# A change to a kernel

A Trainium2 kernel in Tile. Each change is traced through the code before it is run; then its result is given, and at the end why.

## The inputs

From the reference program:

~~~python
D_MODEL = 2048
BATCH = 1
SEQ = 256
DEPTH = 1
GLA_WIDTH = D_MODEL // 2
ATT_WIDTH = D_MODEL - GLA_WIDTH
MIX_WIDTH = GLA_WIDTH + ATT_WIDTH
GLA_HEADS = 4
GLA_DV = GLA_WIDTH // GLA_HEADS
GLA_DK = GLA_DV // 2
GLA_QK = GLA_HEADS * GLA_DK
GLA_GATE_RANK = 16
GLA_GATE_TAU = 16.0
GLA_CHUNK = 64
ATT_HD = 128
ATT_HEADS = ATT_WIDTH // ATT_HD
DIL_CONFIGS = ((128, 1), (512, 4), (2048, 16))
ATT_BLOCK = 128
ROPE_THETA = 10000.0
D_FF = 5632
FFN_RESIDUAL_WEIGHT = 0.5
EPS = 1e-6
IN_SIZES = (GLA_QK, GLA_QK, GLA_WIDTH, GLA_GATE_RANK, GLA_WIDTH, ATT_WIDTH, ATT_WIDTH, ATT_WIDTH)
D_IN = sum(IN_SIZES)
kernel_name = "hymba_gla_dilated_macaron_layer"
_drawn_inputs = setup_inputs
def setup_inputs(seed: int = 0) -> dict:
    key = jax.random.key(seed)
    ks = jax.random.split(key, 20)
    f32 = jnp.float32
    def w(k_, shape, fan_in):
        return jax.random.normal(k_, shape, f32) * (fan_in ** -0.5)
    def gain(k_, n):
        return 1.0 + 0.02 * jax.random.normal(k_, (DEPTH, n), f32)
    return {
        "x": jax.random.normal(ks[0], (BATCH, SEQ, D_MODEL), f32),
        "ffn1_norm": gain(ks[1], D_MODEL),
        "ffn1_w_gate": w(ks[2], (DEPTH, D_MODEL, D_FF), D_MODEL),
        "ffn1_w_up": w(ks[3], (DEPTH, D_MODEL, D_FF), D_MODEL),
        "ffn1_w_down": w(ks[4], (DEPTH, D_FF, D_MODEL), D_FF),
        "mix_norm": gain(ks[5], D_MODEL),
        "w_in": w(ks[6], (DEPTH, D_MODEL, D_IN), D_MODEL),
        "gla_gate_up": w(ks[7], (DEPTH, GLA_GATE_RANK, GLA_QK), GLA_GATE_RANK),
        "gla_gate_bias": 0.1 * jax.random.normal(ks[8], (DEPTH, GLA_QK), f32),
        "gla_out_norm": gain(ks[9], GLA_DV),
        "att_q_norm": gain(ks[10], ATT_HD),
        "att_k_norm": gain(ks[11], ATT_HD),
        "w_out": w(ks[12], (DEPTH, MIX_WIDTH, D_MODEL), MIX_WIDTH),
        "ffn2_norm": gain(ks[13], D_MODEL),
        "ffn2_w_gate": w(ks[14], (DEPTH, D_MODEL, D_FF), D_MODEL),
        "ffn2_w_up": w(ks[15], (DEPTH, D_MODEL, D_FF), D_MODEL),
        "ffn2_w_down": w(ks[16], (DEPTH, D_FF, D_MODEL), D_FF),
    }
def setup_inputs(seed=0):
    import zlib
    import numpy as np
    out = dict(_drawn_inputs(seed))
    spreads = {}
    factors = {'ffn1_norm': 5.268,
     'mix_norm': 3.346,
     'gla_gate_bias': 3.629,
     'gla_out_norm': 7.094,
     'att_q_norm': 8.0,
     'att_k_norm': 8.0,
     'ffn2_norm': 7.601}
    for name, (base, spread) in spreads.items():
        noise = np.random.default_rng([zlib.crc32(name.encode()), seed]).standard_normal(out[name].shape)
        drawn = base * np.exp(spread * noise) if base else spread * noise
        out[name] = __import__('jax').numpy.asarray(drawn.astype(out[name].dtype))
    for name, factor in factors.items():
        out[name] = (out[name] * factor).astype(out[name].dtype)
    return out
~~~

## The kernel

This version passes the check below.

~~~python
import concourse.bass as bass
import concourse.tile as tile
from concourse import mybir
F32 = mybir.dt.float32
F32R = mybir.dt.float32r
U32 = mybir.dt.uint32
AF = mybir.ActivationFunctionType
ALU = mybir.AluOpType
AX = mybir.AxisListType
P = 128
S = 256
D = 2048
FF = 5632
KT = D // P
FT = FF // P
NT = S // P
EPS = 1e-6
WBUF = 4
WARM = 7
GH, GDK, GDV, RANK = 4, 128, 256, 16
AH, HD = 8, 128
C_QG, C_KG, C_VG, C_GL, C_RG, C_QA, C_KA, C_VA = 0, 512, 1024, 2048, 2064, 3088, 4112, 5136
def layer_kernel(tc, x, ffn1_norm, ffn1_w_gate, ffn1_w_up, ffn1_w_down, mix_norm, w_in,
                 gla_gate_up, gla_gate_bias, gla_out_norm, att_q_norm, att_k_norm, w_out,
                 ffn2_norm, ffn2_w_gate, ffn2_w_up, ffn2_w_down, c_sq, c_rope, c_mask, out):
    nc = tc.nc
    x, out = x[0], out[0]
    PSUM = bass.MemoryType.PSUM
    from contextlib import ExitStack
    with ExitStack() as es:
        cst = es.enter_context(tc.tile_pool(name="cst", bufs=1))
        wp = es.enter_context(tc.tile_pool(name="wp", bufs=2))
        pacc = es.enter_context(tc.tile_pool(name="pacc", bufs=6, space=PSUM))
        ptp = es.enter_context(tc.tile_pool(name="ptp", bufs=2, space=PSUM))
        def acc_bank():
            return pacc.tile([P, 512], F32, name="acc", tag="acc")
        def t512(name):
            return cst.tile([P, 512], F32, name=name, tag="t512", bufs=4)
        def tp_bank():
            return ptp.tile([P, 512], F32, name="tp", tag="tp")
        xs = cst.tile([P, NT, D], F32, name="xs")
        hh = cst.tile([P, KT, S], F32R, name="hh")
        hl = cst.tile([P, KT, S], F32R, name="hl")
        ident = cst.tile([P, P], F32, name="ident")
        graw = cst.tile([KT, 3, P], F32, name="graw")
        gT = cst.tile([P, 3 * KT], F32, name="gT")
        mhalf = cst.tile([P, 8], F32, name="mhalf")
        ss = cst.tile([P, NT, 4], F32, name="ss")
        ssum = cst.tile([P, NT], F32, name="ssum")
        rt = cst.tile([P, NT], F32, name="rt")
        rq = cst.tile([P, NT], F32, name="rq")
        junk = cst.tile([P, 512], F32, name="junk")
        def load_x(c):
            for t in range(NT):
                eng = nc.scalar if t else nc.sync
                eng.dma_start(xs[:, t, c * 512:(c + 1) * 512], x[t * P:(t + 1) * P, c * 512:(c + 1) * 512])
        nc.vector.memset(mhalf, -0.5)
        warm = t512("warm")
        nc.vector.memset(warm, 0.0)
        wb = tp_bank()
        for _ in range(WARM):
            nc.tensor.matmul(wb[:, :P], lhsT=warm[:, :P], rhs=warm[:, :P], start=True, stop=True)
        nc.scalar.activation(junk[:, 0:8], mhalf, AF.Silu)
        load_x(0)
        nc.sync.dma_start(ident, c_sq[:, 0:P])
        def transpose(dst, src):
            n = src.shape[0]
            nc.tensor.transpose(dst, src, ident[:n, :n])
        def load_gain(i, g):
            rows = graw[:, i, :]
            nc.scalar.dma_start(rows, g[0].rearrange("(k p) -> k p", p=P))
            b = tp_bank()
            transpose(b[:, :KT], rows)
            nc.vector.tensor_copy(gT[:, i * KT:(i + 1) * KT], b[:, :KT])
        load_gain(0, ffn1_norm)
        def split(dst_h, dst_l, src):
            nc.scalar.activation(dst_h, src, AF.Copy)
            nc.vector.tensor_sub(dst_l, src, dst_h.bitcast(F32))
        def norm_block(t, c, gi):
            b = tp_bank()
            for j in range(4):
                transpose(b[:, j * P:(j + 1) * P], xs[:, t, (4 * c + j) * P:(4 * c + j + 1) * P])
            hf = t512("hf").rearrange("p (j q) -> p j q", j=4)
            g = gT[:, gi * KT + 4 * c:gi * KT + 4 * c + 4].unsqueeze(2).to_broadcast([P, 4, P])
            nc.vector.tensor_mul(hf, b.rearrange("p (j q) -> p j q", j=4), g)
            split(hh[:, 4 * c:4 * c + 4, t * P:(t + 1) * P], hl[:, 4 * c:4 * c + 4, t * P:(t + 1) * P], hf)
        def stat_block(t, c):
            nc.scalar.activation(junk, xs[:, t, c * 512:(c + 1) * 512], AF.Square, accum_out=ss[:, t, c:c + 1])
        def rsqrt(dst, src):
            nc.gpsimd.tensor_tensor(dst, src, mhalf[:, :src.shape[-1]], op=ALU.pow)
        def norm_finish(t):
            nc.vector.tensor_reduce(ssum[:, t:t + 1], ss[:, t, :], axis=AX.X, op=ALU.add)
            nc.vector.tensor_scalar(ssum[:, t:t + 1], ssum[:, t:t + 1], 1.0 / D, EPS, op0=ALU.mult, op1=ALU.add)
            rsqrt(rt[:, t:t + 1], ssum[:, t:t + 1])
        def pair_jobs(srcs, rows):
            return [(srcs, k, i % 2) for i, k in enumerate(rows)]
        def pair(w, c0):
            return [(w, c0), (w, c0 + 512)]
        KIN, KFF = range(KT), range(FT)
        KOUT = list(range(8, KT)) + list(range(8))
        jobs = []
        for wg, wu, wd in ((ffn1_w_gate[0], ffn1_w_up[0], ffn1_w_down[0]), (ffn2_w_gate[0], ffn2_w_up[0], ffn2_w_down[0])):
            for b in range(FF // 512):
                jobs += pair_jobs([(wg, b * 512), (wu, b * 512)], KIN)
            for c in (0, 1024):
                jobs += pair_jobs(pair(wd, c), KFF)
            if wg.tensor.name == ffn1_w_gate.tensor.name:
                for c in (C_QA, C_KA, C_VA):
                    jobs += pair_jobs(pair(w_in[0], c), KIN)
                jobs += ["low"]
                for c in (C_QG, C_VG, C_RG):
                    jobs += pair_jobs(pair(w_in[0], c), KIN)
                for c in (0, 1024):
                    jobs += pair_jobs(pair(w_out[0], c), KOUT)
        AHEAD = 2
        ready = []
        raws = [None]
        started = []
        def wtile(name):
            return wp.tile([P, 2, 512], F32R, name=name, tag=name, bufs=WBUF)
        def prepare():
            if not jobs:
                return
            job = jobs.pop(0)
            if job == "low":
                raw = wp.tile([P, KT, P], F32, name="raw", tag="raw", bufs=3)
                nc.sync.dma_start(raw, w_in[0, :, C_GL:C_GL + P].rearrange("(k p) f -> p k f", p=P))
                got = []
                for i in range(2):
                    wh, wl = (wtile(n).rearrange("p j f -> p (j f)").rearrange("p (k f) -> p k f", f=P) for n in ("wh", "wl"))
                    split(wh, wl, raw[:, 8 * i:8 * i + 8, :])
                    got.append((wh, wl))
                ready.extend(got)
                return
            srcs, k, i = job
            if i == 0:
                raw = raws[0] = wp.tile([P, 2, 2, 512], F32, name="raw", tag="raw", bufs=3)
                (w0, c0), (w1, c1) = srcs
                rows = slice(k * P, (k + 2) * P)
                if not started:
                    started.append(True)
                    for kk in range(2):
                        for j, (w, c) in enumerate(srcs):
                            nc.sync.dma_start(raw[:, kk, j, :], w[(k + kk) * P:(k + kk + 1) * P, c:c + 512])
                elif w0 is w1:
                    nc.sync.dma_start(raw.rearrange("p k j f -> p k (j f)"),
                                      w0[rows, c0:c0 + 1024].rearrange("(k p) f -> p k f", p=P))
                else:
                    for j, (w, c) in enumerate(srcs):
                        nc.sync.dma_start(raw[:, :, j, :], w[rows, c:c + 512].rearrange("(k p) f -> p k f", p=P))
            wh, wl = wtile("wh"), wtile("wl")
            split(wh, wl, raws[0][:, i])
            ready.append((wh, wl))
        def weights():
            while jobs and len(ready) <= AHEAD:
                prepare()
            return ready.pop(0)
        def products(ps, t, acts, ws, first, last, js=((0, 1),)):
            for jj in js:
                for i, ((ah, al, k), (wh, wl)) in enumerate(zip(acts, ws)):
                    sh = ah[:, k, t * P:(t + 1) * P]
                    sl = al[:, k, t * P:(t + 1) * P]
                    for j in jj:
                        nc.tensor.matmul(ps[j], lhsT=sh, rhs=wh[:, j, :], start=first and i == 0, stop=False)
                    for j in jj:
                        nc.tensor.matmul(ps[j], lhsT=sh, rhs=wl[:, j, :], start=False, stop=False)
                    for j in jj:
                        nc.tensor.matmul(ps[j], lhsT=sl, rhs=wh[:, j, :], start=False, stop=last and i == len(ws) - 1)
        later = []
        def run_later(n):
            for _ in range(min(n, len(later))):
                later.pop(0)()
        def column_pair(acts, evac, span=28, due=None, extra=None, final=False):
            ps = [None] * NT
            n = len(acts)
            total = done = 0
            i = 0
            while i < n:
                if i == due:
                    done += len(later)
                    run_later(len(later))
                if extra and i in extra:
                    extra[i]()
                g = WBUF if final and i == n - WBUF else 1
                ws = [weights() for _ in range(g)]
                for t in range(NT):
                    step = 2 * i + t
                    total = max(total, done + len(later))
                    go = max(-(-total * min(step + 1, span) // span) - done, 0)
                    done += min(go, len(later))
                    run_later(go)
                    if i == 0:
                        ps[t] = [acc_bank(), acc_bank()]
                    last = i + g == n
                    products(ps[t], t, acts[i:i + g], ws, i == 0, last, ((0,), (1,)) if g > 1 else ((0, 1),))
                    if last:
                        evac(t, ps[t])
                i += g
        hacts = [(hh, hl, k) for k in range(KT)]
        def ffn(name, done, extra=None, final=False):
            with tc.tile_pool(name=name, bufs=1, reuse_waits="tile") as fp:
                uh = fp.tile([P, FT, S], F32R, name="uh")
                ul = fp.tile([P, FT, S], F32R, name="ul")
                for b in range(FF // 512):
                    def evac(t, ps, b=b):
                        sg, u = t512("sg"), t512("u")
                        nc.scalar.activation(sg, ps[0], AF.Silu, scale=rt[:, t:t + 1])
                        nc.vector.scalar_tensor_tensor(u, ps[1], rt[:, t:t + 1], sg, op0=ALU.mult, op1=ALU.mult)
                        tb = tp_bank()
                        for j in range(4):
                            transpose(tb[:, j * P:(j + 1) * P], u[:, j * P:(j + 1) * P])
                        split(uh[:, 4 * b:4 * b + 4, t * P:(t + 1) * P], ul[:, 4 * b:4 * b + 4, t * P:(t + 1) * P],
                              tb.rearrange("p (j q) -> p j q", j=4))
                    if b:
                        column_pair(hacts, evac)
                    else:
                        column_pair(hacts, evac, span=16, due=14 if extra else 8, extra=extra)
                for cp in range(2):
                    def evac(t, ps, cp=cp):
                        for j in range(2):
                            c = 2 * cp + j
                            blk = xs[:, t, c * 512:(c + 1) * 512]
                            nc.vector.scalar_tensor_tensor(blk, ps[j], 0.5, blk, op0=ALU.mult, op1=ALU.add)
                            done(t, c, blk)
                    column_pair([(uh, ul, k) for k in range(FT)], evac, final=final and cp == 1)
        def first(c):
            if c < 3:
                load_x(c + 1)
            for t in range(NT):
                norm_block(t, c, 0)
                later.append(lambda t=t: stat_block(t, c))
                if c == 3:
                    later.append(lambda t=t: norm_finish(t))
            if c in (2, 3):
                load_gain(c - 1, (mix_norm, ffn2_norm)[c - 2])
        def renorm(t, c, gi):
            later.append(lambda: norm_block(t, c, gi))
            later.append(lambda: stat_block(t, c))
            if c == 3:
                later.append(lambda: norm_finish(t))
        ffn("ffn1", lambda t, c, blk: renorm(t, c, 1), {4 * c: (lambda c=c: first(c)) for c in range(4)})
        with tc.tile_pool(name="mix", bufs=1, reuse_waits="tile") as mp:
            oah = mp.tile([P, AH, S], F32R, name="oah")
            oal = mp.tile([P, AH, S], F32R, name="oal")
            tabs = mp.tile([P, 4, NT, P], F32, name="tabs", tag="tabs")
            bm = mp.tile([P, 3 * P], F32, name="bm")
            csq = mp.tile([P, 3, P], F32, name="csq")
            gup = mp.tile([RANK, 512], F32, name="gup")
            gon = mp.tile([P, GDV], F32, name="gon")
            dec = mp.tile([P, NT, 8], F32, name="dec")
            def big(name, dt=F32):
                return mp.tile([P, 2048], dt, name=name, tag="big", bufs=4)
            def small(name):
                return mp.tile([P, 8], F32, name=name, tag="small", bufs=8)
            gq = mp.tile([P, 2 * P], F32, name="gq", tag="sc", bufs=6)
            rope = mp.tile([P, 2 * P], F32, name="rope", tag="sc", bufs=6)
            rv = rope.rearrange("p (t f) -> p t f", t=NT)
            ld = nc.gpsimd.dma_start
            ld(rv, c_rope.rearrange("(t p) f -> p t f", p=P))
            ld(gq[:, 0:P], att_q_norm[0:1, :].to_broadcast([P, HD]))
            ld(gq[:, P:2 * P], att_k_norm[0:1, :].to_broadcast([P, HD]))
            ld(bm[:, 0:P], c_mask[0:P, 0:P])
            ld(bm[:, P:3 * P], c_mask[P:2 * P, :])
            ld(csq, c_sq[:, P:4 * P].rearrange("p (a q) -> p a q", a=3))
            ld(gup, gla_gate_up[0])
            ld(gon, gla_out_norm[0:1, :].to_broadcast([P, GDV]))
            def rotary_table(i, f):
                for hf in range(2):
                    h0, h1 = hf * 64, 64 - hf * 64
                    for tb, c0, g0, sg in ((0, 0, h0, f), (1, 64, h1, f if hf else -f)):
                        g = gq[:, i * P + g0:i * P + g0 + 64].unsqueeze(1).to_broadcast([P, NT, 64])
                        nc.vector.scalar_tensor_tensor(tabs[:, 2 * i + tb, :, h0:h0 + 64], rv[:, :, c0:c0 + 64], sg, g,
                                                       op0=ALU.mult, op1=ALU.mult)
            def query_scale():
                nc.vector.tensor_scalar(rq, rt, GDK ** -0.5, None, op0=ALU.mult)
            later.append(query_scale)
            later.append(lambda: rotary_table(0, HD ** -0.5))
            later.append(lambda: rotary_table(1, 1.0))
            def head_scale(src, n, w):
                sq, a, rs = small("sq"), small("a"), small("rs")
                for h in range(n):
                    nc.scalar.activation(junk[:, :w], src[:, h * w:(h + 1) * w], AF.Square, accum_out=sq[:, h:h + 1])
                nc.vector.tensor_scalar(a[:, :n], sq[:, :n], 1.0 / w, EPS, op0=ALU.mult, op1=ALU.add)
                rsqrt(rs[:, :n], a[:, :n])
                return rs
            def rotate(i, dst, t, half, xn):
                rs = head_scale(xn, 4, HD)
                m1, m2 = t512("m1"), t512("m2")
                v = lambda a: a.rearrange("p (h d) -> p h d", h=4)
                nc.vector.tensor_mul(v(xn), v(xn), rs[:, :4].unsqueeze(2).to_broadcast([P, 4, HD]))
                A = tabs[:, 2 * i, t, :].unsqueeze(1).to_broadcast([P, 4, HD])
                B = tabs[:, 2 * i + 1, t, :]
                nc.vector.tensor_mul(v(m1), v(xn), A)
                nc.vector.tensor_mul(v(m2)[:, :, 0:64], v(xn)[:, :, 64:128], B[:, 0:64].unsqueeze(1).to_broadcast([P, 4, 64]))
                nc.vector.tensor_mul(v(m2)[:, :, 64:128], v(xn)[:, :, 0:64], B[:, 64:128].unsqueeze(1).to_broadcast([P, 4, 64]))
                nc.vector.tensor_add(m1, m1, m2)
                tb = tp_bank()
                for h in range(4):
                    transpose(tb[:, h * P:(h + 1) * P], m1[:, h * P:(h + 1) * P])
                nc.scalar.activation(dst[:, 4 * half:4 * half + 4, t * P:(t + 1) * P], v(tb), AF.Copy)
            def store(dst, after=None):
                def f(t, ps):
                    for j in range(2):
                        blk = dst[:, t, j * 512:(j + 1) * 512]
                        nc.scalar.activation(blk, ps[j], AF.Copy, scale=rt[:, t:t + 1])
                        if after:
                            later.append(lambda blk=blk, j=j: after(t, j, blk))
                return f
            def tok(a):
                return a.rearrange("p (t f) -> p t f", t=NT)
            xq, qT = big("xq"), big("qT")
            qTv = qT.rearrange("p (h s) -> p h s", h=AH)
            column_pair(hacts, store(tok(xq), lambda t, j, b: rotate(0, qTv, t, j, b)), span=14, due=8)
            xk, kT = big("xk"), big("kT")
            kTv = kT.rearrange("p (h s) -> p h s", h=AH)
            column_pair(hacts, store(tok(xk), lambda t, j, b: rotate(1, kTv, t, j, b)))
            va = big("va")
            vav = tok(va)
            heads = {}
            def scores(h):
                b = tp_bank()
                for t in range(NT):
                    nc.tensor.matmul(b[:, t * P:t * P + (t + 1) * P], lhsT=qTv[:, h, t * P:(t + 1) * P],
                                     rhs=kTv[:, h, :(t + 1) * P], start=True, stop=True)
                sc = mp.tile([P, 3 * P], F32, name="sc", tag="sc", bufs=6)
                nc.vector.tensor_add(sc, b[:, :3 * P], bm)
                nm, l, li = small("nm"), small("l"), small("li")
                for t in range(NT):
                    cols = sc[:, t * P:t * P + (t + 1) * P]
                    nc.vector.reduce_max(nm[:, t:t + 1], cols, axis=AX.X, negate=True)
                    nc.scalar.activation(cols, cols, AF.Exp, bias=nm[:, t:t + 1], accum_out=l[:, t:t + 1])
                nc.vector.reciprocal(li[:, :2], l[:, :2])
                for t in range(NT):
                    cols = sc[:, t * P:t * P + (t + 1) * P]
                    nc.vector.tensor_scalar(cols, cols, li[:, t:t + 1], None, op0=ALU.mult)
                heads[h] = sc
            def values(h):
                sc = heads.pop(h)
                tb = tp_bank()
                for j in range(3):
                    transpose(tb[:, j * P:(j + 1) * P], sc[:, j * P:(j + 1) * P])
                pT = mp.tile([P, 3 * P], F32, name="pT", tag="sc", bufs=6)
                nc.scalar.activation(pT, tb[:, :3 * P], AF.Copy)
                ob = tp_bank()
                v0, v1 = (vav[:, t, h * HD:(h + 1) * HD] for t in range(NT))
                nc.tensor.matmul(ob[:, 0:P], lhsT=v0, rhs=pT[:, 0:P], start=True, stop=True)
                nc.tensor.matmul(ob[:, P:S], lhsT=v0, rhs=pT[:, P:2 * P], start=True, stop=False)
                nc.tensor.matmul(ob[:, P:S], lhsT=v1, rhs=pT[:, 2 * P:3 * P], start=False, stop=True)
                split(oah[:, h, :], oal[:, h, :], ob[:, 0:S])
            column_pair(hacts, store(vav))
            def both(f, h):
                f(h)
                f(h + 1)
            for h in range(0, AH, 2):
                later.append(lambda h=h: both(scores, h))
                if h:
                    later.append(lambda h=h: both(values, h - 2))
            later.append(lambda: both(values, AH - 2))
            def t4k(name):
                return mp.tile([P, NT, 512], F32, name=name, tag=name, bufs=1)
            qg, kg, la, e1, e2, e3 = (t4k(n) for n in ("qg", "kg", "la", "e1", "e2", "e3"))
            def gate_low():
                gb = acc_bank()
                for k in range(KT):
                    if k % 8 == 0:
                        wh, wl = weights()
                    h, l = wh[:, k % 8, :], wl[:, k % 8, :]
                    nc.tensor.matmul(gb[:, :S], lhsT=h, rhs=hh[:, k, :], start=k == 0, stop=False)
                    nc.tensor.matmul(gb[:, :S], lhsT=h, rhs=hl[:, k, :], start=False, stop=False)
                    nc.tensor.matmul(gb[:, :S], lhsT=l, rhs=hh[:, k, :], start=False, stop=k == KT - 1)
                gbias = t512("gbias")
                ld(gbias, gla_gate_bias[0:1, :].to_broadcast([P, 512]))
                gl = mp.tile([RANK, 3 * P], F32, name="gl", tag="sc", bufs=6)
                nc.vector.tensor_copy(gl[:, :S], gb[:RANK, :S])
                for t in range(NT):
                    b = tp_bank()
                    nc.tensor.matmul(b, lhsT=gl[:, t * P:(t + 1) * P], rhs=gup, start=True, stop=True)
                    lg, ab = t512("lg"), t512("ab")
                    nc.vector.scalar_tensor_tensor(lg, b, rt[:, t:t + 1], gbias, op0=ALU.mult, op1=ALU.add)
                    nc.vector.scalar_tensor_tensor(ab, lg, -1.0, lg, op0=ALU.mult, op1=ALU.min)
                    nc.scalar.activation(ab, ab, AF.Exp)
                    nc.scalar.activation(ab, ab, AF.Ln, bias=1.0)
                    nc.vector.scalar_tensor_tensor(la[:, t, :], lg, 0.0, ab, op0=ALU.min, op1=ALU.subtract)
            gate_low()
            def decays(t):
                b = tp_bank()
                for h in range(GH):
                    nc.tensor.matmul(b[:, h * P:(h + 1) * P], lhsT=la[:, t, h * P:(h + 1) * P], rhs=csq[:, 0, :],
                                     start=True, stop=True)
                bt, db = t512("bt"), t512("db")
                nc.scalar.activation(bt, b, AF.Copy)
                v = lambda a: a.rearrange("p (c i) -> p c i", i=64)
                nc.vector.tensor_sub(v(db), v(bt), v(bt)[:, :, 31:32].to_broadcast([P, 8, 64]))
                nc.scalar.activation(e1[:, t, :], db, AF.Exp)
                nc.scalar.activation(e2[:, t, :], db, AF.Exp, scale=-1.0)
                nc.scalar.activation(e3[:, t, :], bt, AF.Exp)
                nc.vector.tensor_copy(dec[:, t, :], v(e3[:, t, :])[:, :, 63])
            def scaled(t):
                for src, dsts in ((qg, (e1, e3)), (kg, (e2,))):
                    tb = tp_bank()
                    for h in range(GH):
                        transpose(tb[:, h * P:(h + 1) * P], src[:, t, h * P:(h + 1) * P])
                    for d in dsts:
                        nc.vector.tensor_mul(d[:, t, :], tb, d[:, t, :])
                b = tp_bank()
                nc.tensor.matmul(b, lhsT=csq[:, 1, :], rhs=la[:, t, :], start=True, stop=True)
                er = t512("er")
                nc.scalar.activation(er, b, AF.Exp)
                nc.vector.tensor_mul(kg[:, t, :], kg[:, t, :], er)
            def evac_qk(t, ps):
                nc.scalar.activation(qg[:, t, :], ps[0], AF.Copy, scale=rq[:, t:t + 1])
                nc.scalar.activation(kg[:, t, :], ps[1], AF.Copy, scale=rt[:, t:t + 1])
            column_pair(hacts, evac_qk, span=32)
            vg, on = big("vg"), big("on")
            vgv, onv = tok(vg), tok(on)
            sms = {}
            def intra(t):
                b = tp_bank()
                for h in range(GH):
                    nc.tensor.matmul(b[:, h * P:(h + 1) * P], lhsT=e2[:, t, h * P:(h + 1) * P],
                                     rhs=e1[:, t, h * P:(h + 1) * P], start=True, stop=True)
                if t == 0:
                    sms["both"] = mp.tile([P, NT, 512], F32, name="sm", tag="tabs")
                sm = sms["both"][:, t, :]
                nc.gpsimd.memset(sm, 0.0)
                v = lambda a: a.rearrange("p (h i) -> p h i", h=GH)
                nc.vector.copy_predicated(v(sm), csq[:, 2, :].bitcast(U32).unsqueeze(1).to_broadcast([P, GH, P]), v(b))
                sms[t] = sm
            for f in (decays, scaled, intra):
                for t in range(NT):
                    later.append(lambda f=f, t=t: f(t))
            column_pair(hacts, store(vgv))
            def gla_head(h):
                st = [None]
                bs = [tp_bank(), tp_bank()]
                for c in range(3):
                    rows = slice((c % 2) * 64, (c % 2) * 64 + 64)
                    kv = bs[c // 2][:, (c % 2) * GDV:(c % 2) * GDV + GDV]
                    nc.tensor.matmul(kv, lhsT=kg[rows, c // 2, h * P:(h + 1) * P],
                                     rhs=vgv[rows, c // 2, h * GDV:(h + 1) * GDV], start=True, stop=True)
                    sn = mp.tile([P, 3 * P], F32, name="st", tag="sc", bufs=6)[:, :GDV]
                    if c == 0:
                        nc.vector.tensor_copy(sn, kv)
                    else:
                        nc.vector.scalar_tensor_tensor(sn, st[c], dec[:, c // 2, 2 * h + c % 2:2 * h + c % 2 + 1],
                                                       kv, op0=ALU.mult, op1=ALU.add)
                    st.append(sn)
                b = tp_bank()
                for t in range(NT):
                    for c in (2 * t, 2 * t + 1):
                        q0 = (c % 2) * 64
                        cols = slice(h * P + q0, h * P + q0 + 64)
                        oc = b[q0:q0 + 64, t * GDV:(t + 1) * GDV]
                        nc.tensor.matmul(oc, lhsT=sms[t][:, cols], rhs=vgv[:, t, h * GDV:(h + 1) * GDV],
                                         start=True, stop=c == 0)
                        if c:
                            nc.tensor.matmul(oc, lhsT=e3[:, t, cols], rhs=st[c], start=False, stop=True)
                rs = head_scale(b, NT, GDV)
                nc.vector.tensor_mul(onv[:, :, h * GDV:(h + 1) * GDV], b.rearrange("p (t d) -> p t d", t=NT),
                                     rs[:, :NT].unsqueeze(2).to_broadcast([P, NT, GDV]))
            ogh, ogl = big("ogh", F32R), big("ogl", F32R)
            oghv, oglv = (a.rearrange("p (k s) -> p k s", k=AH) for a in (ogh, ogl))
            def gated(t, j, sg):
                v = lambda a: a.rearrange("p (h d) -> p h d", h=2)
                nc.vector.tensor_mul(v(sg), v(sg), gon.unsqueeze(1).to_broadcast([P, 2, GDV]))
                nc.vector.tensor_mul(sg, sg, onv[:, t, j * 512:(j + 1) * 512])
                tb = tp_bank()
                for i in range(4):
                    transpose(tb[:, i * P:(i + 1) * P], sg[:, i * P:(i + 1) * P])
                split(oghv[:, 4 * j:4 * j + 4, t * P:(t + 1) * P], oglv[:, 4 * j:4 * j + 4, t * P:(t + 1) * P],
                      tb.rearrange("p (j q) -> p j q", j=4))
            def evac_r(t, ps):
                for j in range(2):
                    sg = t512("sg")
                    nc.scalar.activation(sg, ps[j], AF.Silu, scale=rt[:, t:t + 1])
                    later.append(lambda j=j, sg=sg: gated(t, j, sg))
            for h in range(GH):
                later.append(lambda h=h: gla_head(h))
            column_pair(hacts, evac_r)
            oacts = [(oah, oal, k) for k in range(8)] + [(oghv, oglv, k) for k in range(8)]
            for cp in range(2):
                def evac(t, ps, cp=cp):
                    for j in range(2):
                        c = 2 * cp + j
                        blk = xs[:, t, c * 512:(c + 1) * 512]
                        nc.vector.tensor_add(blk, blk, ps[j])
                        renorm(t, c, 2)
                column_pair(oacts, evac, span=4, due=8 if cp == 0 else None)
        def done2(t, c, blk):
            eng = nc.scalar if c % 2 else nc.sync
            eng.dma_start(out[t * P:(t + 1) * P, c * 512:(c + 1) * 512], blk)
        ffn("ffn2", done2, final=True)
_INS = ['x', 'ffn1_norm', 'ffn1_w_gate', 'ffn1_w_up', 'ffn1_w_down', 'mix_norm', 'w_in', 'gla_gate_up',
        'gla_gate_bias', 'gla_out_norm', 'att_q_norm', 'att_k_norm', 'w_out', 'ffn2_norm', 'ffn2_w_gate',
        'ffn2_w_up', 'ffn2_w_down']
def _constants():
    import numpy as np
    i = np.arange(P)
    same = (i[:, None] // 64) == (i[None, :] // 64)
    tri = same & (i[:, None] <= i[None, :])
    rev = same & (i[:, None] > i[None, :])
    sq = np.concatenate([np.eye(P), tri / 16.0, rev / 16.0, tri], axis=1).astype(np.float32)
    inv = (1.0 / (np.float32(10000.0) ** (np.arange(64, dtype=np.float32) / np.float32(64)))).astype(np.float32)
    ang = np.arange(S, dtype=np.float32)[:, None] * inv[None, :]
    rope = np.concatenate([np.cos(ang), np.sin(ang)], axis=1).astype(np.float32)
    d = np.arange(S)[:, None] - np.arange(S)[None, :]
    cnt = ((d >= 0) & (d <= 128)).astype(int) + ((d >= 0) & (d % 4 == 0)) + ((d >= 0) & (d % 16 == 0))
    mask = np.where(cnt > 0, np.log(np.maximum(cnt, 1)), -1e30).astype(np.float32)
    return {"c_sq": sq, "c_rope": rope, "c_mask": mask}
def kernel(**inputs):
    import numpy as _np
    import concourse.bacc as _bacc
    import concourse.tile as _tile
    from concourse import mybir as _mybir
    from concourse.bass_utils import run_bass_kernel_spmd as _run
    nc = _bacc.Bacc("TRN2", target_bir_lowering=False, num_devices=1)
    arrays, args = {}, []
    for name, a in [(n, inputs[n]) for n in _INS] + list(_constants().items()):
        a = _np.ascontiguousarray(a)
        arrays[f"in_{name}_dram"] = a
        args.append(nc.dram_tensor(f"in_{name}_dram", a.shape, _mybir.dt.from_np(a.dtype), kind="ExternalInput").ap())
    args.append(nc.dram_tensor("out_0_dram", (1, S, D), _mybir.dt.float32, kind="ExternalOutput").ap())
    with _tile.TileContext(nc, schedule_with_timeline_sim=True) as tc:
        layer_kernel(tc, *args)
    r = _run(nc, [arrays], core_ids=[0])
    return r.results[0]["out_0_dram"]
~~~

## The check

Each version is built for the chip and then run in the instruction-level simulator with its race detector on. The run must end, and the outputs must be finite and agree with the reference within bounds. A version can fail by a data race, a semaphore race, a deadlock, NaN or inf, wrong values, a read of memory that it has not written, or a refusal by the build. The simulator fills memory that was never written with NaN and refuses most reads of bytes that still belong to an earlier tile. Tile gives a tile its slot at its first write; tiles of one tag take their slots in the order in which the code first writes them, while other ready work may be reordered; a deadlock over slots is found when the kernel is built.

## Change 1, to the kernel above

~~~diff
--- before.py
+++ after.py
@@ -20,11 +20,10 @@
 GH, GDK, GDV, RANK = 4, 128, 256, 16
 AH, HD = 8, 128
 C_QG, C_KG, C_VG, C_GL, C_RG, C_QA, C_KA, C_VA = 0, 512, 1024, 2048, 2064, 3088, 4112, 5136
-def layer_kernel(tc, x, ffn1_norm, ffn1_w_gate, ffn1_w_up, ffn1_w_down, mix_norm, w_in,
-                 gla_gate_up, gla_gate_bias, gla_out_norm, att_q_norm, att_k_norm, w_out,
-                 ffn2_norm, ffn2_w_gate, ffn2_w_up, ffn2_w_down, c_sq, c_rope, c_mask, out):
+def layer_kernel(tc, x, xT, gains, gla_gate_up, gla_gate_bias, gla_out_norm, att_q_norm, att_k_norm,
+                 w_ff1, w_dn1, w_mix, w_low, w_out, w_ff2, w_dn2, c_sq, c_rope, c_mask, out):
     nc = tc.nc
-    x, out = x[0], out[0]
+    out = out[0]
     PSUM = bass.MemoryType.PSUM
     from contextlib import ExitStack
     with ExitStack() as es:
@@ -42,7 +41,6 @@
         hh = cst.tile([P, KT, S], F32R, name="hh")
         hl = cst.tile([P, KT, S], F32R, name="hl")
         ident = cst.tile([P, P], F32, name="ident")
-        graw = cst.tile([KT, 3, P], F32, name="graw")
         gT = cst.tile([P, 3 * KT], F32, name="gT")
         mhalf = cst.tile([P, 8], F32, name="mhalf")
         ss = cst.tile([P, NT, 4], F32, name="ss")
@@ -50,10 +48,6 @@
         rt = cst.tile([P, NT], F32, name="rt")
         rq = cst.tile([P, NT], F32, name="rq")
         junk = cst.tile([P, 512], F32, name="junk")
-        def load_x(c):
-            for t in range(NT):
-                eng = nc.scalar if t else nc.sync
-                eng.dma_start(xs[:, t, c * 512:(c + 1) * 512], x[t * P:(t + 1) * P, c * 512:(c + 1) * 512])
         nc.vector.memset(mhalf, -0.5)
         warm = t512("warm")
         nc.vector.memset(warm, 0.0)
@@ -61,18 +55,11 @@
         for _ in range(WARM):
             nc.tensor.matmul(wb[:, :P], lhsT=warm[:, :P], rhs=warm[:, :P], start=True, stop=True)
         nc.scalar.activation(junk[:, 0:8], mhalf, AF.Silu)
-        load_x(0)
-        nc.sync.dma_start(ident, c_sq[:, 0:P])
+        nc.scalar.dma_start(gT, gains)
+        nc.gpsimd.dma_start(ident, c_sq[:, 0:P])
         def transpose(dst, src):
             n = src.shape[0]
             nc.tensor.transpose(dst, src, ident[:n, :n])
-        def load_gain(i, g):
-            rows = graw[:, i, :]
-            nc.scalar.dma_start(rows, g[0].rearrange("(k p) -> k p", p=P))
-            b = tp_bank()
-            transpose(b[:, :KT], rows)
-            nc.vector.tensor_copy(gT[:, i * KT:(i + 1) * KT], b[:, :KT])
-        load_gain(0, ffn1_norm)
         def split(dst_h, dst_l, src):
             nc.scalar.activation(dst_h, src, AF.Copy)
             nc.vector.tensor_sub(dst_l, src, dst_h.bitcast(F32))
@@ -92,26 +79,10 @@
             nc.vector.tensor_reduce(ssum[:, t:t + 1], ss[:, t, :], axis=AX.X, op=ALU.add)
             nc.vector.tensor_scalar(ssum[:, t:t + 1], ssum[:, t:t + 1], 1.0 / D, EPS, op0=ALU.mult, op1=ALU.add)
             rsqrt(rt[:, t:t + 1], ssum[:, t:t + 1])
-        def pair_jobs(srcs, rows):
-            return [(srcs, k, i % 2) for i, k in enumerate(rows)]
-        def pair(w, c0):
-            return [(w, c0), (w, c0 + 512)]
-        KIN, KFF = range(KT), range(FT)
-        KOUT = list(range(8, KT)) + list(range(8))
-        jobs = []
-        for wg, wu, wd in ((ffn1_w_gate[0], ffn1_w_up[0], ffn1_w_down[0]), (ffn2_w_gate[0], ffn2_w_up[0], ffn2_w_down[0])):
-            for b in range(FF // 512):
-                jobs += pair_jobs([(wg, b * 512), (wu, b * 512)], KIN)
-            for c in (0, 1024):
-                jobs += pair_jobs(pair(wd, c), KFF)
-            if wg.tensor.name == ffn1_w_gate.tensor.name:
-                for c in (C_QA, C_KA, C_VA):
-                    jobs += pair_jobs(pair(w_in[0], c), KIN)
-                jobs += ["low"]
-                for c in (C_QG, C_VG, C_RG):
-                    jobs += pair_jobs(pair(w_in[0], c), KIN)
-                for c in (0, 1024):
-                    jobs += pair_jobs(pair(w_out[0], c), KOUT)
+        jobs = [(w, i, k) for w in (w_ff1, w_dn1) for i in range(w.shape[0]) for k in range(2)]
+        jobs += [(w_mix, i, k) for i in range(3 * KT // 2) for k in range(2)] + ["low"]
+        jobs += [(w_mix, i, k) for i in range(3 * KT // 2, 3 * KT) for k in range(2)]
+        jobs += [(w, i, k) for w in (w_out, w_ff2, w_dn2) for i in range(w.shape[0]) for k in range(2)]
         AHEAD = 2
         ready = []
         raws = [None]
@@ -124,7 +95,7 @@
             job = jobs.pop(0)
             if job == "low":
                 raw = wp.tile([P, KT, P], F32, name="raw", tag="raw", bufs=3)
-                nc.sync.dma_start(raw, w_in[0, :, C_GL:C_GL + P].rearrange("(k p) f -> p k f", p=P))
+                nc.sync.dma_start(raw, w_low.rearrange("p (k f) -> p k f", f=P))
                 got = []
                 for i in range(2):
                     wh, wl = (wtile(n).rearrange("p j f -> p (j f)").rearrange("p (k f) -> p k f", f=P) for n in ("wh", "wl"))
@@ -132,24 +103,16 @@
                     got.append((wh, wl))
                 ready.extend(got)
                 return
-            srcs, k, i = job
-            if i == 0:
+            w, i, k = job
+            if k == 0:
                 raw = raws[0] = wp.tile([P, 2, 2, 512], F32, name="raw", tag="raw", bufs=3)
-                (w0, c0), (w1, c1) = srcs
-                rows = slice(k * P, (k + 2) * P)
-                if not started:
-                    started.append(True)
-                    for kk in range(2):
-                        for j, (w, c) in enumerate(srcs):
-                            nc.sync.dma_start(raw[:, kk, j, :], w[(k + kk) * P:(k + kk + 1) * P, c:c + 512])
-                elif w0 is w1:
-                    nc.sync.dma_start(raw.rearrange("p k j f -> p k (j f)"),
-                                      w0[rows, c0:c0 + 1024].rearrange("(k p) f -> p k f", p=P))
-                else:
-                    for j, (w, c) in enumerate(srcs):
-                        nc.sync.dma_start(raw[:, :, j, :], w[rows, c:c + 512].rearrange("(k p) f -> p k f", p=P))
+                flat = raw.rearrange("p k j f -> p (k j f)")
+                parts = 1 if started else 4
+                started.append(True)
+                for c in range(0, 2048, 2048 // parts):
+                    nc.sync.dma_start(flat[:, c:c + 2048 // parts], w[i, :, c:c + 2048 // parts])
             wh, wl = wtile("wh"), wtile("wl")
-            split(wh, wl, raws[0][:, i])
+            split(wh, wl, raws[0][:, k])
             ready.append((wh, wl))
         def weights():
             while jobs and len(ready) <= AHEAD:
@@ -214,7 +177,7 @@
                     if b:
                         column_pair(hacts, evac)
                     else:
-                        column_pair(hacts, evac, span=16, due=14 if extra else 8, extra=extra)
+                        column_pair(hacts, evac, span=16, due=15 if extra else 8, extra=extra)
                 for cp in range(2):
                     def evac(t, ps, cp=cp):
                         for j in range(2):
@@ -223,22 +186,31 @@
                             nc.vector.scalar_tensor_tensor(blk, ps[j], 0.5, blk, op0=ALU.mult, op1=ALU.add)
                             done(t, c, blk)
                     column_pair([(uh, ul, k) for k in range(FT)], evac, final=final and cp == 1)
-        def first(c):
-            if c < 3:
-                load_x(c + 1)
-            for t in range(NT):
-                norm_block(t, c, 0)
-                later.append(lambda t=t: stat_block(t, c))
-                if c == 3:
-                    later.append(lambda t=t: norm_finish(t))
-            if c in (2, 3):
-                load_gain(c - 1, (mix_norm, ffn2_norm)[c - 2])
+        xTv = xT.rearrange("(k p) s -> p k s", p=P)
+        def first(i):
+            xt = t512("xt").rearrange("p (k s) -> p k s", k=2)
+            nc.scalar.dma_start(xt, xTv[:, 2 * i:2 * i + 2, :])
+            for j in range(2):
+                k = 2 * i + j
+                g = gT[:, k:k + 1]
+                nc.scalar.activation(hh[:, k, :], xt[:, j, :], AF.Copy, scale=g)
+                nc.vector.scalar_tensor_tensor(hl[:, k, :], xt[:, j, :], g, hh[:, k, :].bitcast(F32),
+                                               op0=ALU.mult, op1=ALU.subtract)
+        def load_x(t):
+            tc.keep_in_program_order(nc.sync.dma_start(xs[:, t, :], x[t * P:(t + 1) * P, :]))
+            for c in range(4):
+                later.append(lambda c=c: stat_block(t, c))
+            later.append(lambda: norm_finish(t))
         def renorm(t, c, gi):
             later.append(lambda: norm_block(t, c, gi))
             later.append(lambda: stat_block(t, c))
             if c == 3:
                 later.append(lambda: norm_finish(t))
-        ffn("ffn1", lambda t, c, blk: renorm(t, c, 1), {4 * c: (lambda c=c: first(c)) for c in range(4)})
+        ahead = {2 * i: (lambda i=i: first(i + 2)) for i in range(KT // 2 - 2)}
+        ahead.update({9 + t: (lambda t=t: load_x(t)) for t in range(NT)})
+        first(0)
+        first(1)
+        ffn("ffn1", lambda t, c, blk: renorm(t, c, 1), ahead)
         with tc.tile_pool(name="mix", bufs=1, reuse_waits="tile") as mp:
             oah = mp.tile([P, AH, S], F32R, name="oah")
             oal = mp.tile([P, AH, S], F32R, name="oal")
@@ -257,13 +229,13 @@
             rv = rope.rearrange("p (t f) -> p t f", t=NT)
             ld = nc.gpsimd.dma_start
             ld(rv, c_rope.rearrange("(t p) f -> p t f", p=P))
-            ld(gq[:, 0:P], att_q_norm[0:1, :].to_broadcast([P, HD]))
-            ld(gq[:, P:2 * P], att_k_norm[0:1, :].to_broadcast([P, HD]))
+            ld(gq[:, 0:P], att_q_norm.unsqueeze(0).to_broadcast([P, HD]))
+            ld(gq[:, P:2 * P], att_k_norm.unsqueeze(0).to_broadcast([P, HD]))
             ld(bm[:, 0:P], c_mask[0:P, 0:P])
             ld(bm[:, P:3 * P], c_mask[P:2 * P, :])
             ld(csq, c_sq[:, P:4 * P].rearrange("p (a q) -> p a q", a=3))
-            ld(gup, gla_gate_up[0])
-            ld(gon, gla_out_norm[0:1, :].to_broadcast([P, GDV]))
+            ld(gup, gla_gate_up)
+            ld(gon, gla_out_norm.unsqueeze(0).to_broadcast([P, GDV]))
             def rotary_table(i, f):
                 for hf in range(2):
                     h0, h1 = hf * 64, 64 - hf * 64
@@ -369,7 +341,7 @@
                     nc.tensor.matmul(gb[:, :S], lhsT=h, rhs=hl[:, k, :], start=False, stop=False)
                     nc.tensor.matmul(gb[:, :S], lhsT=l, rhs=hh[:, k, :], start=False, stop=k == KT - 1)
                 gbias = t512("gbias")
-                ld(gbias, gla_gate_bias[0:1, :].to_broadcast([P, 512]))
+                ld(gbias, gla_gate_bias.unsqueeze(0).to_broadcast([P, 512]))
                 gl = mp.tile([RANK, 3 * P], F32, name="gl", tag="sc", bufs=6)
                 nc.vector.tensor_copy(gl[:, :S], gb[:RANK, :S])
                 for t in range(NT):
@@ -490,9 +462,34 @@
             eng = nc.scalar if c % 2 else nc.sync
             eng.dma_start(out[t * P:(t + 1) * P, c * 512:(c + 1) * 512], blk)
         ffn("ffn2", done2, final=True)
-_INS = ['x', 'ffn1_norm', 'ffn1_w_gate', 'ffn1_w_up', 'ffn1_w_down', 'mix_norm', 'w_in', 'gla_gate_up',
-        'gla_gate_bias', 'gla_out_norm', 'att_q_norm', 'att_k_norm', 'w_out', 'ffn2_norm', 'ffn2_w_gate',
-        'ffn2_w_up', 'ffn2_w_down']
+def _pairs(*ws):
+    import numpy as np
+    a = np.stack(ws)
+    n, k, f = a.shape
+    nb = f * n // 1024
+    if n == 1:
+        a = a[0].reshape(k // 256, 2, P, nb, 2, 512).transpose(3, 0, 2, 1, 4, 5)
+    else:
+        a = a.reshape(2, k // 256, 2, P, nb, 512).transpose(4, 1, 3, 2, 0, 5)
+    return a.reshape(nb * (k // 256), P, 2048)
+def _layout(i):
+    import numpy as np
+    i = {n: np.asarray(a) for n, a in i.items()}
+    x, w_in, w_out = i["x"][0], i["w_in"][0], i["w_out"][0]
+    cols = (C_QA, C_KA, C_VA, C_QG, C_VG, C_RG)
+    return {
+        "x": x,
+        "xT": x.T,
+        "gains": np.concatenate([i[n][0].reshape(KT, P).T for n in ("ffn1_norm", "mix_norm", "ffn2_norm")], axis=1),
+        **{n: i[n][0] for n in ("gla_gate_up", "gla_gate_bias", "gla_out_norm", "att_q_norm", "att_k_norm")},
+        "w_ff1": _pairs(i["ffn1_w_gate"][0], i["ffn1_w_up"][0]),
+        "w_dn1": _pairs(i["ffn1_w_down"][0]),
+        "w_mix": np.concatenate([_pairs(w_in[:, c:c + 1024]) for c in cols]),
+        "w_low": w_in[:, C_GL:C_GL + P].reshape(KT, P, P).transpose(1, 0, 2).reshape(P, KT * P),
+        "w_out": _pairs(np.concatenate([w_out[1024:], w_out[:1024]])),
+        "w_ff2": _pairs(i["ffn2_w_gate"][0], i["ffn2_w_up"][0]),
+        "w_dn2": _pairs(i["ffn2_w_down"][0]),
+    }
 def _constants():
     import numpy as np
     i = np.arange(P)
@@ -515,7 +512,7 @@
     from concourse.bass_utils import run_bass_kernel_spmd as _run
     nc = _bacc.Bacc("TRN2", target_bir_lowering=False, num_devices=1)
     arrays, args = {}, []
-    for name, a in [(n, inputs[n]) for n in _INS] + list(_constants().items()):
+    for name, a in {**_layout(inputs), **_constants()}.items():
         a = _np.ascontiguousarray(a)
         arrays[f"in_{name}_dram"] = a
         args.append(nc.dram_tensor(f"in_{name}_dram", a.shape, _mybir.dt.from_np(a.dtype), kind="ExternalInput").ap())
~~~

### Trace

1. Hunks in order.
   - Signature: weights, `xT` and `gains` arrive as pre-packed DRAM arrays, and `x` is now 2-D.
   - `graw`, the old `load_x` and `load_gain` go. `gT` [128, 48] is filled by one scalar-queue DMA, `ident` by a gpsimd DMA.
   - `jobs` is rebuilt as (w, i, k) tuples.
   - `prepare` loads `w[i]` as [128, 2048], the first in four parts.
   - `due` goes from 14 to 15 in the first pair of ffn1.
   - `first(i)` now loads `xt` (tag `t512`, 4 slots) and writes `hh`/`hl` rows 2i and 2i+1. A new `load_x(t)` writes `xs` and queues statistics. A dict `ahead` replaces the old `extra`.
   - Small parameters use `unsqueeze(0)`.
   - `_pairs`, `_layout` and the host loop are new.

2. Host packing, gate and up. Does `_pairs` match what `products` reads? For ffn1, n=2, k=2048, f=5632, so nb = 5632*2//1024 = 11. The reshape is (2, 8, 2, 128, 11, 512) and the transpose (4,1,3,2,0,5) gives (11, 8, 128, 2, 2, 512), that is block, k pair, partition, kk, source j, column. The flat row of 2048 is kk, j, f, and `raw.rearrange("p k j f -> p (k j f)")` has the same order. `w.shape[0]` is 88, giving 176 jobs, equal to 11 column pairs of 16 k. The match holds.

3. Host packing, single matrices. For the down weights, k=5632, f=2048, nb=2: (22, 2, 128, 2, 2, 512) transposed by (3,0,2,1,4,5) gives (2, 22, 128, 2, 2, 512), or 44 entries and 88 jobs for two pairs of 44. `w_mix` is six blocks of 8 entries, 48 in all. Its first 24 are QA, KA, VA, then "low", then QG, VG, RG, in the order of the column pairs. `w_out` has its rows 1024 and up first, as the old `KOUT` had, and `oacts` begins with the attention part. The order agrees.

4. The "low" job: `w_low` is [128, 16*128] with k outer and f inner, and `w_low.rearrange("p (k f) -> p k f", f=P)` fits raw [P, 16, 128]. The gains: each of three [16, 128] arrays is transposed to [128, 16] and joined to [128, 48], and `gT[:, gi * KT + 4 * c ...]` reads the same columns as before. Both agree with their readers.

5. New operands. `nc.scalar.activation(hh[:, k, :], xt[:, j, :], AF.Copy, scale=g)` has a [128,1] SBUF scale; the Trainium skill's ScalarE page allows scale as a per-partition pointer. `scalar_tensor_tensor` computes xt*g - hh, with `gT`, `xt` and `hh` all starting at partition 0, so the quadrant warning of the VectorE page is not touched. `xt` has 2*256 = 512 floats, which is the `t512` shape. The operands are legal.

6. `tc.keep_in_program_order(...)` is a builder call whose definition is not printed. Nothing is guessed about it.

7. Which rows of `hh` are produced before use? `hacts = [(hh, hl, k) for k in range(KT)]` and the first pair of ffn1 consumes acts[i] with k = i, for i = 0..15. Before `ffn`, `first(0)` writes k 0,1 and `first(1)` writes k 2,3. The rest depends on `ahead`.

8. Build `ahead` by hand. `range(KT // 2 - 2)` is range(6), so `{2 * i: first(i + 2)}` gives:
   - 0: first(2), writing k 4,5
   - 2: first(3), writing k 6,7
   - 4: first(4), writing k 8,9
   - 6: first(5), writing k 10,11
   - 8: first(6), writing k 12,13
   - 10: first(7), writing k 14,15

   Then `ahead.update({9 + t: ... for t in range(NT)})` with NT = 2 has keys 9 and 10. Does key 10 already exist? It does. `update` replaces the value, so the entry at 10 becomes `load_x(1)` and the lambda for `first(7)` is gone.

9. Is `first(7)` called anywhere else? The only calls are `first(0)`, `first(1)` and the lambdas in `ahead`. `extra[i]()` runs one callable per i. Thus i=0,2,4,6,8 run first(2) to first(6), i=9 runs `load_x(0)`, i=10 runs `load_x(1)`, and no code writes `hh[:, 14:16, :]` or `hl[:, 14:16, :]` before i=14.

10. Does another writer cover those rows? The old `norm_block(t, c, 0)` is no longer called with gain 0. `renorm(t, c, 1)` writes rows 12..15 only at c=3, queued by the evacuation of the last down pair of ffn1, long after the eleven gate/up pairs. No memset touches `hh`. At i=14, `products` issues `lhsT=sh` with `sh = ah[:, 14, t * P:(t + 1) * P]`, and `sl` from `hl` likewise; these bytes have no writer.

11. What do these bytes hold? `hh` is in `cst`, bufs=1, its own slot opened at the start, so no earlier tile's data lies there. They are bytes never written, which the simulator fills with NaN. Tile's dependencies come from access history; a region with no earlier write gives the matmul nothing to wait for, so the read takes place. NaN as a stationary operand would spread over both accumulators of both token tiles, then through Silu, the transposes and every later layer.

12. Remaining places. `load_x(0)` and `load_x(1)` do both run, so `xs` is full before `stat_block`. At `due=15` all queued stats and `norm_finish` run, before the evacuation at i=15 reads `rt`. Slots of `t512`: warm and seven xt tiles rotate over four slots, each released after its reads; no cycle is seen. `started` makes only the first load split in four parts of 512 columns, together covering 2048.

13. Weighing. The dropped `first(7)` is certain on every schedule: rows 14 and 15 of `hh` and `hl` are read unwritten in the first column pair, both tokens, all eleven blocks. NaN in the output is its consequence, met after the read itself. The unprinted `keep_in_program_order` remains the only other uncertainty, and it is not judged. The forecast is a failure by a read of memory never written, which may be reported through the NaN it carries.

Verdict before the run: it reads memory that it has not written, or goes out of bounds (chance of passing: 3 in 100).

### Result

The version read memory that it had not written, or went out of bounds.

~~~text
RuntimeError: Attempt to read data for sbuf tensor hh_68 (id: 7) accessed memory that's uninitialized
~~~

## Trying a fix

Steps 8 and 9 found this: the tensor `hh_68` of the message is `hh`, whose rows 14 and 15 lose their only writer, `first(7)`, at key 10 of `ahead`. A repair needs separate keys; stepping the `load_x` keys by two keeps them odd, and the `first` keys are even.

~~~diff
--- before.py
+++ after.py
@@ -208,5 +208,5 @@
                 later.append(lambda: norm_finish(t))
         ahead = {2 * i: (lambda i=i: first(i + 2)) for i in range(KT // 2 - 2)}
-        ahead.update({9 + t: (lambda t=t: load_x(t)) for t in range(NT)})
+        ahead.update({9 + 2 * t: (lambda t=t: load_x(t)) for t in range(NT)})
         first(0)
         first(1)
~~~

Keys 9 and 11 now hold the two loads of `x`, and key 10 runs `first(7)`, so rows 14 and 15 of `hh` and `hl` are written before i=14. Both loads still queue their statistics before `due=15`, ahead of the evacuation. One more `xt` tile passes through the four `t512` slots, each freed after its reads. The unprinted `keep_in_program_order` and a fault hidden behind this early stop remain the risks. Chance of passing: 88 in 100.

The patched version passed the check.

The run confirms that all sixteen rows of `hh` and `hl` now have a writer before their reads; the patched version was not run on a chip. The patch cures the fault and adds no ordering; it gives up only that `load_x(1)` is queued at i=11 instead of i=10. One correction: `first(7)` is not the only writer of rows 14 and 15 in the whole kernel. It is the only one before the last down pair of ffn1, whose evacuation queues `norm_block` at c=3 through `renorm`, and that writes rows 12 to 15.

## Why change 1 failed

The rule comes from the code and the check: `dict.update` overwrites an equal key, and the simulator refuses a matmul's read of unwritten SBUF, as here. Before the change `norm_block` filled all sixteen rows through keys 0, 4, 8 and 12.

A chip would be harmed too (not run): the matmul would multiply whatever SBUF held by the weights, and the products of blocks 14 and 15 of x's features (columns 1792 to 2047) would be missing.

The trace in hindsight. The forecast was right. Steps 8 and 9 decided it, and step 10 rightly found that `renorm` writes those rows only later. Step 12 is false in a detail that changes nothing: it has the queued statistics run at `due=15`, but with `span=16` every step from i=8 on empties `later`, so they run at i=9 and i=10, still before `rt` is read. The result settles that the read is refused at once, rather than showing first as NaN, which step 13 had left open. Step 6 left `keep_in_program_order` unjudged, since its body is not printed; the patched version keeps that call and passes.

To carry over. When scheduled calls are merged into one dict by computed keys, list the keys of both parts and check that none coincide unless the replacement is meant. `update` drops the earlier call without an error, and whatever only that call would have written before its readers stays unwritten.
